# A change to a kernel

A Trainium2 kernel in Tile. Each change is traced through the code before it is run; then its result is given, and at the end why.

## The inputs

From the reference program:

~~~python
D_MODEL = 1024
BATCH = 1
SEQ = 512
DEPTH = 2
GRID_W = 64
CTX_LEN = 256
NORM_EPS = 1e-6
N_MOD = 6
POOL_WINDOWS = (2, 4, 8, 16)
POOL_GROUP = 64
POOL_WIDTH = POOL_GROUP * len(POOL_WINDOWS)
N_HEADS = 8
N_KV_HEADS = 2
HEAD_DIM = 64
Q_PER_KV = N_HEADS // N_KV_HEADS
ATTN_WIDTH = N_HEADS * HEAD_DIM
KV_WIDTH = N_KV_HEADS * HEAD_DIM
Q_BLOCK = 128
ROPE_THETA = 10000.0
HG_HEADS = 4
HG_DK = 64
HG_DV = 64
HG_WIDTH = HG_HEADS * HG_DK
HG_CHUNK = 16
D_FF = ((8 * D_MODEL + 3 * 256 - 1) // (3 * 256)) * 256
IN_SIZES = (POOL_WIDTH,
            ATTN_WIDTH, KV_WIDTH, KV_WIDTH,
            HG_WIDTH, HG_WIDTH,
            HG_WIDTH, HG_WIDTH,
            HG_WIDTH,
            D_MODEL, D_MODEL, D_MODEL)
IN_WIDTH = sum(IN_SIZES)
IN_SPLITS = tuple(int(s) for s in np.cumsum(IN_SIZES)[:-1])
kernel_name = "hybrid_pool_gqa_hgrn2_dit_trunk"
_drawn_inputs = setup_inputs
def setup_inputs(seed: int = 0) -> dict:
    key = jax.random.key(seed)
    ks = jax.random.split(key, 24)
    f32 = jnp.float32
    nrm = lambda k, shape, s: jax.random.normal(k, shape, f32) * s
    return {
        'x': nrm(ks[0], (BATCH, SEQ, D_MODEL), 1.0),
        'c': nrm(ks[1], (BATCH, D_MODEL), 1.0),
        'ctx': nrm(ks[2], (BATCH, CTX_LEN, D_MODEL), 1.0),
        'c_ctx': nrm(ks[3], (D_MODEL,), 1.0),
        'w_ada': nrm(ks[4], (DEPTH, D_MODEL, N_MOD * D_MODEL), 0.5 * D_MODEL ** -0.5),
        'b_ada': nrm(ks[5], (DEPTH, N_MOD * D_MODEL), 0.01),
        'norm1_w': 1.0 + nrm(ks[6], (DEPTH, D_MODEL), 0.02),
        'w_in': nrm(ks[7], (DEPTH, D_MODEL, IN_WIDTH), D_MODEL ** -0.5),
        'pool_w': nrm(ks[8], (DEPTH, len(POOL_WINDOWS), POOL_GROUP, POOL_GROUP), POOL_GROUP ** -0.5),
        'pool_scale': 1.0 + nrm(ks[9], (DEPTH, POOL_WIDTH), 0.1),
        'q_norm_w': 1.0 + nrm(ks[10], (DEPTH, HEAD_DIM), 0.02),
        'k_norm_w': 1.0 + nrm(ks[11], (DEPTH, HEAD_DIM), 0.02),
        'hg_lb_logits': nrm(ks[12], (DEPTH, 2, HG_WIDTH), 0.5),
        'hg_norm_w': 1.0 + nrm(ks[13], (DEPTH, HG_DV), 0.02),
        'w_branch_pool': nrm(ks[14], (DEPTH, POOL_WIDTH, D_MODEL), POOL_WIDTH ** -0.5),
        'w_branch_attn': nrm(ks[15], (DEPTH, ATTN_WIDTH, D_MODEL), ATTN_WIDTH ** -0.5),
        'w_branch_hg': nrm(ks[16], (DEPTH, HG_WIDTH, D_MODEL), HG_WIDTH ** -0.5),
        'w_out': nrm(ks[17], (DEPTH, D_MODEL, D_MODEL), D_MODEL ** -0.5),
        'norm2_w': 1.0 + nrm(ks[18], (DEPTH, D_MODEL), 0.02),
        'w_ffn_in': nrm(ks[19], (DEPTH, D_MODEL, 2 * D_FF), D_MODEL ** -0.5),
        'w_ffn_out': nrm(ks[20], (DEPTH, D_FF, D_MODEL), D_FF ** -0.5),
    }
def setup_inputs(seed=0):
    import zlib
    import numpy as np
    out = dict(_drawn_inputs(seed))
    spreads = {}
    factors = {'ctx': 5.298,
     'b_ada': 3.652,
     'norm1_w': 6.532,
     'pool_scale': 2.673,
     'q_norm_w': 8.0,
     'k_norm_w': 8.0,
     'hg_norm_w': 8.0,
     'norm2_w': 6.79}
    for name, (base, spread) in spreads.items():
        noise = np.random.default_rng([zlib.crc32(name.encode()), seed]).standard_normal(out[name].shape)
        drawn = base * np.exp(spread * noise) if base else spread * noise
        out[name] = jnp.asarray(drawn.astype(out[name].dtype))
    for name, factor in factors.items():
        out[name] = (out[name] * factor).astype(out[name].dtype)
    return out
~~~

## The kernel

This version passes the check below. Parts that the changes do not touch are left out, as marked.

~~~python
from collections import deque
from contextlib import ExitStack
from itertools import chain
import numpy as np
import concourse.bass as bass
import concourse.tile as tile
from concourse import mybir
from concourse._compat import with_exitstack
F32 = mybir.dt.float32
F32R = mybir.dt.float32r
U8 = mybir.dt.uint8
AF = mybir.ActivationFunctionType
ALU = mybir.AluOpType
AX = mybir.AxisListType
P = 128
D = 1024
KD = D // P
LC = 256
LX = 512
T = LC + LX
DEPTH = 2
EPS = 1e-6
NCH = T // P
DFF = 2816
NJ = DFF // P
JG = ((0, 8), (8, 7), (15, 7))
LEVELS = (1, 2, 4, 8, 16, 32, 64)
WINDOWS = (2, 4, 8, 16)
PADW = 800
PC0, PX0 = 8, 280
NB_ADA = 48
VECW = 48 + 8 + 8 + 2 + 1 + 1 + 1
O_B, O_N1, O_N2, O_PS, O_QN, O_KN, O_HN = 0, 48, 56, 64, 66, 67, 68
O_LB = DEPTH * VECW
PACE = {'hn': 3.5, 'gap': (6.4, 10.2), 'hg': (2.9, 2.6), 'att': (1.7, 1.5), 'head': (2.0, 0.6), 'last': (1.5, 1.2), 'tail': (7.0, 5.0)}
class Trunk:
    def __init__(self, ctx, tc, a):
        self.ctx, self.tc, self.nc, self.a = ctx, tc, tc.nc, a
        self.uid = 0
        self.fq = deque()
        self.side = deque()
        self.credit = 0.0
        self.ahead = 0
        self.pooled = []
        self.pend, self.after = iter(()), lambda: None
    def nm(self, s):
        self.uid += 1
        return f"{s}_{self.uid}"
    def t(self, pool, shape, dt, tag, bufs=None):
        kw = {} if bufs is None else {"bufs": bufs}
        return pool.tile(list(shape), dt, tag=tag, name=self.nm(tag), **kw)
    def pool(self, name, bufs=1, side=None):
        return self.tc.tile_pool(name=name, bufs=bufs, side=side)
    def queue(self, g):
        self.fq.append(g)
        return g
    def fill(self, us):
        self.side_step()
        self.credit += us
        while self.credit > 0 and self.fq:
            try:
                self.credit -= next(self.fq[0])
            except StopIteration:
                self.fq.popleft()
        self.credit = min(self.credit, 0.0)
    def side_step(self, all=False):
        while self.side:
            try:
                next(self.side[0])
                if not all:
                    return
            except StopIteration:
                self.side.popleft()
    def finish(self, g=None):
        while self.fq and (g is None or g in self.fq):
            for _ in self.fq[0]:
                pass
            self.fq.popleft()
        self.credit = 0.0
    @staticmethod
    def now(g):
        try:
            while True:
                next(g)
        except StopIteration as e:
            return e.value
    def setup(self):
        nc, tc, ctx = self.nc, self.tc, self.ctx
        self.cp = ctx.enter_context(self.pool("const"))
        self.hp = ctx.enter_context(self.pool("h"))
        self.wp = ctx.enter_context(self.pool("w", bufs=3))
        self.pa = ctx.enter_context(tc.tile_pool(name="pa", bufs=4, space=bass.MemoryType.PSUM))
        self.pgs = ctx.enter_context(ExitStack())
        self.pg = self.pgs.enter_context(tc.tile_pool(name="pg", bufs=2, space=bass.MemoryType.PSUM))
        self.wide = True
        self.dp = ctx.enter_context(tc.tile_pool(name="dr", bufs=1, space=bass.MemoryType.DRAM))
        cp = self.cp
        self.cact = self.t(cp, [P, KD, 32], F32, "cact")
        nc.sync.dma_start(out=self.cact, in_=self.a["cT"])
        nc.scalar.activation(self.cact, self.cact, AF.Silu)
        self.vec = self.t(cp, [P, DEPTH * VECW + 8], F32, "vec")
# ... lines 102 to 129 left out
        self.hnw = [self.t(cp, [P, 1], F32, f"hnw{l}") for l in range(DEPTH)]
        for l in range(DEPTH):
            nc.vector.tensor_scalar(out=self.hnw[l], in0=self.v(l, O_HN, 1), scalar1=0.5, scalar2=0.0, op0=ALU.mult, op1=ALU.add)
    def v(self, l, off, n):
        return self.vec[:, l * VECW + off:l * VECW + off + n]
    def ada_group(self, pool, l, fs, bufs, step):
        nc = self.nc
        n = 4 // len(fs)
        ps = self.t(self.pa, [P, P], F32, "att")
# ... lines 139 to 158 left out
        yield 0.2
    def mod_add(self, l, f0, n, src, nv):
        b = self.v(l, O_B, 48)[:, f0:f0 + n].unsqueeze(2).to_broadcast([P, n, nv])
        self.nc.vector.tensor_tensor(out=self.mod[l][:, f0:f0 + n, 0:nv], in0=src, in1=b, op=ALU.add)
    def mod_derive(self, l, f0, n, nv):
        i, d0 = f0 // 8, f0 % 8
        m = self.mod[l][:, f0:f0 + n, 0:nv]
        if i in (1, 4):
            w = self.v(l, O_N1 if i == 1 else O_N2, 8)[:, d0:d0 + n].unsqueeze(2).to_broadcast([P, n, nv])
            self.nc.vector.scalar_tensor_tensor(out=self.A[l][i // 4][:, d0:d0 + n, 0:nv], in0=m, scalar=1.0, in1=w, op0=ALU.add, op1=ALU.mult)
        if i == 2:
            self.nc.vector.tensor_scalar(out=self.g1h[l][:, d0:d0 + n, 0:nv], in0=m, scalar1=0.5, scalar2=0.0, op0=ALU.mult, op1=ALU.add)
    def ada_rows(self, pool, l):
# ... lines 172 to 176 left out
        for f in range(NB_ADA):
# ... lines 178 to 187 left out
            yield
    def with_ada(self, g):
        i = 0
        while True:
            try:
                yield next(g)
            except StopIteration as e:
                return e.value
            if i % 2 == 0:
                yield next(self.ada, 0.0)
            i += 1
    def load_w(self, src, shape, pool=None, tag=""):
        nc = self.nc
        pool = pool or self.wp
        with self.tc.high_priority(self.ahead):
            raw = self.t(self.wp, shape, F32, "raw", bufs=2)
            nc.sync.dma_start(out=raw, in_=src)
            hi = self.t(pool, shape, F32R, tag + "hi")
            nc.scalar.copy(hi, raw)
            lo = self.t(pool, shape, F32R, tag + "lo")
            nc.vector.tensor_sub(lo, raw, hi.bitcast(F32))
        return hi, lo
    def segs(self, full):
        return ((0, LC), (LC, T)) if full else ((LC, T),)
    def acc(self, segs):
        if self.wide:
            c0 = segs[0][0]
            return Acc([(c0, T, self.t(self.pg, [P, 1024], F32, "g")[:, 256 + c0:])])
        return Acc([(s0, s1, self.t(self.pg, [P, 512], F32, "g")[:, 0:s1 - s0]) for s0, s1 in segs])
    def mm3(self, ps, whi, wlo, xhi, xlo, segs, first, last):
        nc = self.nc
        for i, (w, x) in enumerate(((whi, xhi), (wlo, xhi), (whi, xlo))):
            for s0, s1 in segs:
                nc.tensor.matmul(ps.part(s0, s1), w, x[:, s0:s1], start=(first and i == 0), stop=(last and i == 2))
    def gemm_h(self, w, segs):
        hi, lo = w
        ps = self.acc(segs)
        for kk in range(KD):
            self.mm3(ps, hi[:, kk, :], lo[:, kk, :], self.h[0][kk], self.h[1][kk], segs, kk == 0, kk == KD - 1)
            yield 3 * sum(s1 - s0 for s0, s1 in segs) / 2370.0
        return ps
    def split(self, hi, lo, src):
        self.nc.scalar.copy(hi, src)
        self.nc.vector.tensor_sub(lo, src, hi.bitcast(F32))
    def rsqrt(self, out, ps, tmp, eng=None):
        nc = self.nc
        eng = eng or nc.vector
        nc.scalar.activation(out, ps, AF.Abs_reciprocal_sqrt, bias=self.eps)
        eng.scalar_tensor_tensor(out=tmp, in0=ps, scalar=EPS, in1=out, op0=ALU.add, op1=ALU.mult)
        eng.scalar_tensor_tensor(out=tmp, in0=tmp, scalar=-0.5, in1=out, op0=ALU.mult, op1=ALU.mult)
        eng.scalar_tensor_tensor(out=out, in0=tmp, scalar=1.5, in1=out, op0=ALU.add, op1=ALU.mult)
    def new_h(self):
        self.h = [[self.t(self.hp, [P, T], F32R, f"h{i}{d}") for d in range(KD)] for i in range(2)]
    def norm(self, x, A, B, g0, g1, pool, nb=4, order=range(KD)):
        nc = self.nc
        n = g1 - g0
        acc = self.t(pool, [P, n], F32, "nacc")
        for d in order:
            if d == order[0]:
                nc.scalar.activation(acc, x[d][:, g0:g1], AF.Square)
            else:
                sq = self.t(pool, [P, n], F32, "nsq", bufs=nb)
# ... lines 250 to 254 left out
        for s0, s1 in parts:
            ps = self.t(self.pa, [P, 512], F32, "att")
            o = slice(s0 - g0, s1 - g0)
            nc.tensor.matmul(ps[:, :s1 - s0], self.onesd, acc[:, o], start=True, stop=True)
            tmp = self.t(pool, [P, s1 - s0], F32, "nsq", bufs=nb)
            self.rsqrt(r[:, o], ps[:, :s1 - s0], tmp)
        yield
        hi, lo = self.h
        for d in range(KD):
            if d > 0 and d % 2 == 0:
                yield
            for s0, s1 in parts:
# ... lines 267 to 269 left out
                nc.scalar.activation(hi[d][:, s0:s1], tm, AF.Identity, bias=B[:, d, v:v + 1])
                if d % 2 == 0:
                    nc.vector.scalar_tensor_tensor(out=lo[d][:, s0:s1], in0=tm, scalar=B[:, d, v:v + 1], in1=hi[d][:, s0:s1].bitcast(F32), op0=ALU.add, op1=ALU.subtract)
                else:
                    nc.scalar.activation(tm, tm, AF.Identity, bias=B[:, d, v:v + 1])
                    nc.gpsimd.tensor_sub(lo[d][:, s0:s1], tm, hi[d][:, s0:s1].bitcast(F32))
    def headnorm(self, dst, src, c0, w, pool, tag, tagr):
        nc = self.nc
        sq = self.t(pool, [P, T], F32, tag, bufs=2 if tag == tagr else None)
        nc.scalar.activation(sq[:, c0:], src[:, c0:], AF.Square)
        self.fill(PACE['hn'])
        r = self.t(pool, [P, T], F32, tagr, bufs=2 if tag == tagr else None)
        for s0, s1 in self.segs(c0 == 0):
            ps = self.t(self.pa, [P, 512], F32, "att")
            n = s1 - s0
            nc.tensor.matmul(ps[:, :n], self.blk, sq[:, s0:s1], start=True, stop=True)
            self.rsqrt(r[:, s0:s1], ps[:, :n], sq[:, s0:s1])
        nc.vector.scalar_tensor_tensor(out=dst[:, c0:], in0=src[:, c0:], scalar=w, in1=r[:, c0:], op0=ALU.mult, op1=ALU.mult)
    def rope_lat(self, q, pool, tag):
        nc = self.nc
        sh = self.t(pool, [P, T], F32, tag, bufs=2)
        nc.vector.stream_shuffle(sh[:, LC:], q[:, LC:], [i ^ 16 for i in range(32)])
        nc.gpsimd.tensor_mul(sh[:, LC:], sh[:, LC:], self.rope[:, 1])
        nc.vector.tensor_mul(q[:, LC:], q[:, LC:], self.rope[:, 0])
        nc.vector.tensor_add(q[:, LC:], q[:, LC:], sh[:, LC:])
    def vproj(self, l, ws, side):
        nc = self.nc
        with self.pool("vw", side=side) as vp:
            hi = self.t(vp, [P, KD, 384], F32R, "vhi")
            lo = self.t(vp, [P, KD, 384], F32R, "vlo")
            for i in range(3):
                raw = self.t(self.wp, [P, KD, P], F32, "raw", bufs=2)
                with self.tc.high_priority(self.ahead):
                    nc.sync.dma_start(out=raw, in_=ws[i])
                    s = slice(i * P, i * P + P)
                    nc.scalar.copy(hi[:, :, s], raw)
                    nc.vector.tensor_sub(lo[:, :, s], raw, hi[:, :, s].bitcast(F32))
            for tt in (2, 3, 4, 5, 0, 1):
                ps = self.t(self.pa, [P, 512], F32, "att")
                c = slice(tt * P, tt * P + P)
                for kk in range(KD):
# ... lines 311 to 315 left out
                nc.scalar.copy(self.Vv[:, tt, :], ps[:, 256:384])
    def hgrn_proj(self, l, ws, full, hp, out):
        nc = self.nc
        c0 = 0 if full else LC
# ... lines 320 to 325 left out
        ps = yield from self.gemm_h(self.load_w(ws[2], [P, KD, P]), self.segs(full))
        q = self.t(hp, [P, T], F32, "hq")
        for s0, s1, a in ps:
            nc.scalar.copy(q[:, s0:s1], a)
        out.append(q)
    def hgrn(self, l, p, kkq, full, hp, bo):
        nc = self.nc
        c0 = 0 if full else LC
        ch0 = c0 // P
        F = PACE['hg'][l]
# ... lines 336 to 344 left out
        AT = self.t(hp, [P, 2, NCH, P], F32, "AT")
        def plain(X):
            return lambda ph, c: X[ph, c * P:(c + 1) * P]
        def pick(X, s0, n, h, ph=slice(0, P)):
            a = X[ph, 0, s0:s0 + n]
            return bass.AP(a.tensor, a.offset, [a.ap[0], (2 * h, n // (2 * h)), (T + h, 2), (1, h)])
# ... lines 351 to 365 left out
        K = self.t(hp, [P, T], F32, "K")
# ... lines 367 to 374 left out
        for li, h in enumerate(LEVELS):
# ... lines 376 to 378 left out
            def upd(X, e, s0, b):
                x = X[:, s0:].rearrange("p (n e h) -> p n e h", e=2, h=h)[:, :, e, :]
                n0 = s0 // (2 * h)
                nc.vector.tensor_tensor(out=x, in0=x, in1=b[:, n0:].unsqueeze(2).to_broadcast([P, nb - n0, h]), op=ALU.mult)
            def grow():
                upd(k[:, 0], 0, 0, two[:, 0, :, 1])
                upd(k[:, 1], 1, 0, two[:, 1, :, 0])
                upd(qq[:, 1], 1, c0, two[:, 0, :, 0])
                upd(qq[:, 0], 0, c0, two[:, 1, :, 1])
                nc.vector.tensor_mul(nxt, two[:, :, :, 0], two[:, :, :, 1])
            mk = self.masks[:, li, :].unsqueeze(1)
            K = self.t(hp, [P, T], F32, "K")
# ... lines 391 to 400 left out
        for dirn, src in ((0, k[:, 0]), (1, k[:, 1])):
# ... lines 402 to 408 left out
        for g in ((0, 2), (2, 4), (4, 5)):
            for dirn in range(2):
# ... lines 411 to 414 left out
                for i in range(*g):
                    c, nx = order[i], order[i + 1]
                    for hd in range(2):
# ... lines 418 to 420 left out
                        else:
                            nc.vector.scalar_tensor_tensor(out=st[ph, dirn, nx, ph], in0=st[ph, dirn, c, ph], scalar=dec[ph, dirn, c:c + 1], in1=pt[ph, i - g[0], ph], op0=ALU.mult, op1=ALU.add)
            self.fill(1.5)
        o = self.t(hp, [P, T], F32, "K")
        for g0 in range(ch0, NCH, 4):
            g = range(g0, min(g0 + 4, NCH))
            pt = self.t(self.pa, [P, 4, P], F32, "att")
            for i, c in enumerate(g):
                sl = slice(c * P, (c + 1) * P)
                nc.tensor.matmul(pt[:, i, :], st[:, 0, c, :], qq[:, 1, sl], start=True, stop=False)
                nc.tensor.matmul(pt[:, i, :], st[:, 1, c, :], qq[:, 0, sl], start=False, stop=False)
                for hd in range(2):
                    nc.tensor.matmul(pt[64 * hd:64 * hd + 64, i, :], self.Vt[:, c, p * P + 64 * hd:p * P + 64 * hd + 64], AT[:, hd, c, :], start=False, stop=True)
            n = len(g)
            nc.scalar.copy(o[:, g0 * P:(g0 + n) * P], pt[:, :n].rearrange("p c t -> p (c t)"))
        on = self.t(hp, [P, T], F32, "K")
        self.headnorm(on, o, c0, self.hnw[l], hp, "Q", "f")
        nc.vector.tensor_mul(on[:, c0:], on[:, c0:], self.hg_gate[p][:, c0:])
        self.split(bo[0][p][:, c0:], bo[1][p][:, c0:], on[:, c0:])
    def poolmix(self, l, t, w, full, pool):
        nc = self.nc
        ps = yield from self.gemm_h(self.load_w(w, [P, KD, P]), self.segs(full))
        u = self.t(pool, [P, PADW], F32, "pu", bufs=2)
        a2 = self.t(pool, [P, PADW], F32, "pa")
        a4 = self.t(pool, [P, PADW], F32, "pb")
        b = 0 if full else PX0 - 16
        n = PADW
        nc.gpsimd.memset(u[:, b:], 0.0)
        segs = (((0, LC), PC0), ((LC, T), PX0)) if full else (((LC, T), PX0),)
        for (s0, s1), o in segs:
            nc.scalar.copy(u[:, o:o + s1 - s0], ps.part(s0, s1))
        self.side.append(self.windows(t, u, a2, a4, b, full, segs, pool))
        sc = self.v(l, O_PS, 2)[:, t:t + 1]
        self.pooled.append((t, u, sc, segs))
    def windows(self, t, u, a2, a4, b, full, segs, pool):
# ... lines 456 to 474 left out
        for ph, s in halves:
            for (s0, s1), o in segs:
# ... lines 477 to 480 left out
                yield
    def poolout(self, t, bo):
        nc = self.nc
        t, u, sc, segs = self.pooled.pop(0)
        self.side_step(True)
        yield 1.3
        for (s0, s1), o in segs:
            m = s1 - s0
            pt = self.t(self.pa, [P, 512], F32, "att")
            nc.tensor.matmul(pt[:, :m], self.poolw[:, t, :], u[:, o:o + m], start=True, stop=True)
            nc.scalar.activation(bo[0][t][:, s0:s1], pt[:, :m], AF.Copy, scale=sc)
            nc.vector.scalar_tensor_tensor(out=bo[1][t][:, s0:s1], in0=pt[:, :m], scalar=sc, in1=bo[0][t][:, s0:s1].bitcast(F32), op0=ALU.mult, op1=ALU.subtract)
    def attn_setup(self, ap):
        nc = self.nc
        self.qs2 = [[self.t(ap, [P, T], F32R, f"qs2{i}{o}") for o in range(2)] for i in range(2)]
        self.kl = [[self.t(ap, [P, T], F32R, f"kl{kv}{o}") for o in range(2)] for kv in range(2)]
        for o in range(2):
            pl = slice(64 - 64 * o, 128 - 64 * o)
            for i in range(2):
                nc.gpsimd.memset(self.kl[i][o][pl, :].bitcast(F32), 1.0)
                nc.gpsimd.memset(self.qs2[i][o][pl, :].bitcast(F32), 0.0)
        self.m2 = self.t(ap, [P, 2, 32], F32, "m2")
        nc.gpsimd.memset(self.m2, 0.0)
        self.kv = [None, None]
    def attn_kv(self, kv, k, ap):
        nc = self.nc
        ko = slice(64 * kv, 64 * kv + 64)
        khh = self.t(ap, [P, T], F32R, f"khh{kv}")
        for o in (kv, 1 - kv):
            nc.scalar.copy(khh[64 * o:64 * o + 64, :], k[ko, :])
        for o in (kv, 1 - kv):
            nc.vector.tensor_sub(self.kl[kv][o][64 * o:64 * o + 64, :], k[ko, :], khh[ko, :].bitcast(F32))
        self.kv[kv] = khh
    def attn_max(self, p, q, full, ap):
        nc = self.nc
        c0 = 0 if full else LC
# ... lines 517 to 527 left out
        self.head = (s, mx)
# ... lines 529 to 551 left out
    def attn_rows(self, p, full):
        nc = self.nc
        c0 = 0 if full else LC
        q0 = c0 // P
        n, nr = NCH - q0, 2 * NCH
        pt = self.t(self.pa, [P, P], F32, "att")
        nc.tensor.transpose(pt[:64, :], self.m2.rearrange("p a b -> p (a b)"), self.ident)
        for o in range(2):
            b, r = 64 - 64 * o, 32 * o
            nc.vector.tensor_tensor(out=self.qs2[p % 2][o][b:b + nr, c0:].rearrange("p (a b) -> p a b", b=P), in0=pt[r:r + nr].unsqueeze(1).to_broadcast([nr, n, P]), in1=self.mneg[r:r + nr, q0:].unsqueeze(2).to_broadcast([nr, n, P]), op=ALU.mult)
        return self.head[0]
    def attn_pv(self, p, s, full, ap, oun, sm, hooks):
        nc = self.nc
        kv = p // 2
        khh, kl, s2 = self.kv[kv], self.kl[kv], self.qs2[p % 2]
        vs = slice(64 * kv, 64 * kv + 64)
        jobs = [(LC, T, (sk,)) for sk in range(NCH)]
        if full:
            jobs.append((0, LC, (0, 1)))
        es, pvs = {}, {}
        tot = self.t(ap, [P, 2, LX], F32, "tot")
        def score(i):
            s0, s1, sks = jobs[i]
            n = s1 - s0
            e = es[i] = self.t(ap, [P, 2, 512], F32, "e", bufs=3)
            for o in range(2):
                pst = self.t(self.pa, [P, 512], F32, "att")
                for u, sk in enumerate(sks):
                    kc = slice(sk * P, (sk + 1) * P)
                    nc.tensor.matmul(pst[:, u * n:(u + 1) * n], khh[:, kc], s[o][:, s0:s1], start=True, stop=False)
                    nc.tensor.matmul(pst[:, u * n:(u + 1) * n], kl[o][:, kc], s2[o][:, s0:s1], start=False, stop=True)
                nc.scalar.activation(e[:, o, :], pst, AF.Exp, scale=0.125)
            if s0 > 0 and i > 0:
                nc.vector.tensor_add(tot, es[0] if i == 1 else tot, e)
        def pair(out, w, i, n, start, stop):
            for u, sk in enumerate(jobs[i][2]):
                for o in range(2):
                    nc.tensor.matmul(out[64 * o:64 * o + 64, :n], w(sk), es[i][:, o, u * n:(u + 1) * n], start=(start and u == 0), stop=(stop and u == len(jobs[i][2]) - 1))
        def value(i):
            s0, s1, sks = jobs[i]
            n = s1 - s0
            if s0 not in pvs:
                pvs[s0] = self.t(self.pa, [P, 512], F32, "att")
            pv = pvs[s0]
            last = sks[-1] == (1 if s0 == 0 else NCH - 1)
            pair(pv, lambda sk: self.Vv[:, sk, vs], i, n, sks[0] == 0, last)
            if last:
                nc.scalar.copy(oun.get()[:, s0:s1], pv[:, :n])
            if s0 == 0:
                ps = self.t(self.pa, [P, 512], F32, "att")
                pair(ps, lambda sk: self.onesd[:, 0:64], i, n, True, True)
                nc.scalar.copy(sm.get()[:, s0:s1], ps[:, :n])
        score(0)
        hooks(0)
        score(1)
        for i in range(len(jobs)):
            hooks(i + 1)
            value(i)
            if i + 2 < len(jobs):
                score(i + 2)
        return tot
    def attention(self, l, k, qproj, full, ap, bo):
        c0 = 0 if full else LC
        F, FH, FL = PACE['att'][l], PACE['head'][l], PACE['last'][l]
        q = self.now(qproj(0))
        self.attn_kv(0, k, ap)
        self.fill(6.0)
        nxt = self.attn_max(0, q, full, ap)
        next(nxt)
        q = self.now(qproj(1))
        for _ in nxt:
            self.fill(0.6)
        self.fill(3.0)
        s = self.attn_rows(0, full)
        self.fill(3.0)
        late = iter(())
        for p in range(4):
            nxt = self.attn_max(p + 1, q, full, ap) if p < 3 else None
            hi, lo = bo[0][p], bo[1][p]
            oun = Lazy(lambda: self.t(ap, [P, T], F32, "ntmp", bufs=2))
            state = {}
            def hooks(i):
                if i > 0:
                    next(late, None)
                if i == 5:
                    self.now(late)
                if nxt is not None:
                    if i < 4:
                        next(nxt, None)
                        next(nxt, None)
                    elif i == 4:
                        for _ in nxt:
                            pass
                    elif i == 5:
                        state["s"] = self.attn_rows(p + 1, full)
                if i == 5 and p < 2:
                    state["q"] = self.now(qproj(p + 2))
                if i == 3 and p == 0:
                    self.attn_kv(1, k, ap)
                self.fill(F if nxt is not None else FL)
            sm = Lazy(lambda: self.t(ap, [P, T], F32, "sm"))
            tot = self.attn_pv(p, s, full, ap, oun, sm, hooks)
            late = self.attn_out(c0, oun.get(), tot, sm.get(), hi, lo)
            if p == 3:
                self.now(late)
            self.fill(FH)
            s, q = state.get("s"), state.get("q")
    def attn_out(self, c0, oun, tot, sm, hi, lo):
        nc = self.nc
        ps = self.t(self.pa, [P, 512], F32, "att")
        for o in range(2):
            nc.tensor.matmul(ps[64 * o:64 * o + 64, :], self.onesd[:, 0:64], tot[:, o, :], start=True, stop=True)
        nc.scalar.copy(sm[:, LC:], ps)
        yield
        for s0 in range(c0, T, 128):
            nc.vector.reciprocal(sm[:, s0:s0 + 128], sm[:, s0:s0 + 128])
            if c0 > 0 or s0 % 256 > 0:
                yield
        nc.vector.scalar_tensor_tensor(out=oun[:, c0:], in0=oun[:, c0:], scalar=1.0 / D, in1=sm[:, c0:], op0=ALU.mult, op1=ALU.mult)
        self.split(hi[:, c0:], lo[:, c0:], oun[:, c0:])
    def gate(self, w, full, pool):
        c0 = 0 if full else LC
        ps = yield from self.gemm_h(w, self.segs(full))
        t = self.t(pool, [P, T], F32, "tanh", bufs=2)
        for s0, s1, a in ps:
            self.nc.scalar.activation(t[:, s0:s1], a, AF.Tanh, scale=0.5)
        return t
    def branch(self, w, col, nk, bo, full):
        ps = self.acc(self.segs(full))
        hi, lo = w
        for kk in range(nk):
            self.mm3(ps, hi[:, kk, col:col + P], lo[:, kk, col:col + P], bo[0][kk], bo[1][kk], self.segs(full), kk == 0, kk == nk - 1)
            yield 3 * sum(s1 - s0 for s0, s1 in self.segs(full)) / 2370.0
        return ps
    def early_gates(self, ws, full, pool, ready):
        c0 = 0 if full else LC
        for d in range(KD):
            if ready.stop:
                return
            g = self.gate(self.load_w(ws[d], [P, KD, P]), full, pool)
            th = yield from g
            self.nc.sync.dma_start(out=ready.dr[d][:, c0:], in_=th[:, c0:])
            ready.n = d + 1
    def merge(self, ws, wsrc, nk, bo, full, pool, done, prev=None, ready=None):
        nc = self.nc
        c0 = 0 if full else LC
        per = 8 // nk
        wb = th = None
        for d in range(KD + 1):
            nth = None
            if d < KD and ready is not None and d < ready.n:
                nth = self.t(pool, [P, T], F32, "tanh", bufs=2)
                nc.sync.dma_start(out=nth[:, c0:], in_=ready.dr[d][:, c0:])
            elif d < KD:
                g = self.gate(self.load_w(ws[d], [P, KD, P]), full, pool)
                nth = yield from (g if d == 0 else self.with_ada(g))
            if d > 0:
                e = d - 1
                if e % per == 0:
                    wb = self.load_w(wsrc[e // per], [P, nk, P * per])
                y = self.t(pool, [P, T], F32, "ybuf", bufs=1 if ready is None else 2)
                if prev is not None:
                    nc.sync.dma_start(out=y[:, c0:], in_=prev[e][:, c0:])
                ps = yield from self.with_ada(self.branch(wb, (e % per) * P, nk, bo, full))
                t = y if prev is None else th
                for s0, s1, a in ps:
                    nc.vector.scalar_tensor_tensor(out=t[:, s0:s1], in0=th[:, s0:s1], scalar=1.0, in1=a, op0=ALU.add, op1=ALU.mult)
                if prev is not None:
                    nc.gpsimd.tensor_add(y[:, c0:], y[:, c0:], th[:, c0:])
                done(e, y)
            th = nth
    def layer(self, l, full, pre):
        nc, tc = self.nc, self.tc
        near, far = ("left", "right") if full else ("right", "left")
        c0 = 0 if full else LC
        segs = self.segs(full)
        W = self.a["w_in"][l]
        with tc.manual_schedule(engines={mybir.EngineType.SP}) if full else ExitStack():
            gates = pre([W[p] for p in range(2)])
        mp = tc.tile_pool(name=f"mp{l}", bufs=1, side=near)
# ... lines 732 to 735 left out
        hgp = tc.tile_pool(name=f"hg{l}", bufs=1, side=near)
        hg = hgp.__enter__()
        self.poolw = self.t(hg, [P, 2, P], F32, "poolw")
        nc.gpsimd.dma_start(out=self.poolw, in_=self.a["pool_w"][l])
        self.hg_gate = [self.t(hg, [P, T], F32, f"hgate{p}") for p in range(2)]
        for t, ps in zip(self.hg_gate, gates):
# ... lines 742 to 755 left out
        hwp = QP(hws.enter_context(tc.tile_pool(name=f"hw{l}", bufs=1, side=near)))
        kkq = [[], []]
        self.now(self.hgrn_proj(l, [W[i] for i in (5, 6, 7)], full, hwp, kkq[0]))
# ... lines 759 to 761 left out
        mgp = tc.tile_pool(name=f"mg{l}", bufs=1, side=far)
# ... lines 763 to 771 left out
        def spill(i):
            return lambda d, y: nc.sync.dma_start(out=ydr[i][d][:, c0:], in_=y[:, c0:])
        self.ada = iter(())
        def swap():
            pps.close()
            if full:
                ap = pps.enter_context(self.pool("ada1", side=far))
                self.ada = chain.from_iterable(self.ada_group(ap, 0, (f,), 7, KD // 2) for f in range(16, 48, 4))
            yield 0.0
# ... lines 781 to 785 left out
        self.finish()
        assert next(self.ada, None) is None
        pps.close()
        hws.close()
        hgp.__exit__(None, None, None)
        bap = tc.tile_pool(name=f"ba{l}", bufs=1, side=near)
        bae = bap.__enter__()
        bo_a = [[self.t(bae, [P, T], F32R, f"boa{i}{t}") for t in range(4)] for i in range(2)]
        atp = tc.tile_pool(name=f"at{l}", bufs=1, side=near)
        at = atp.__enter__()
        self.attn_setup(at)
        self.queue(self.merge([W[26 + d] for d in range(KD)], self.a["w_bh"][l], 2, bo_h, full, mge, spill(1), ydr[0]))
        ready = Ready([self.t(self.dp, [P, T], F32, f"tdr{d}") for d in range(KD)])
        self.queue(self.early_gates([W[34 + d] for d in range(KD)], full, mge, ready))
        k = self.t(at, [P, T], F32, "sm")
        ps = self.now(self.gemm_h(self.load_w(W[21], [P, KD, P]), self.segs(True)))
        for s0, s1, a in ps:
            nc.scalar.copy(k[:, s0:s1], a)
        self.headnorm(k, k, 0, self.v(l, O_KN, 1), at, "ntmp", "ntmp")
        self.rope_lat(k, at, "ntmp")
        def qproj(i):
            q = self.t(at, [P, T], F32, "q")
            ps = yield from self.gemm_h(self.load_w(W[22 + i], [P, KD, P]), segs)
            for s0, s1, a in ps:
                nc.scalar.copy(q[:, s0:s1], a)
            self.headnorm(q, q, c0, self.v(l, O_QN, 1), at, "ntmp", "ntmp")
            self.rope_lat(q, at, "ntmp")
            return q
        self.attention(l, k, qproj, full, at, bo_a)
        self.fill(PACE['tail'][l])
        ready.stop = True
        self.finish()
        atp.__exit__(None, None, None)
        mgp.__exit__(None, None, None)
        yp = tc.tile_pool(name=f"y{l}", bufs=1, side=far)
        ype = yp.__enter__()
        yh = [[self.t(ype, [P, T], F32R, f"y{i}{d}") for d in range(KD)] for i in range(2)]
        adp = ExitStack()
        ymp = adp.enter_context(self.pool(f"ym{l}", side=far))
        for c in self.merge([W[34 + d] for d in range(KD)], self.a["w_ba"][l], 4, bo_a, full, ymp,
                            lambda d, y: self.split(yh[0][d][:, c0:], yh[1][d][:, c0:], y[:, c0:]), ydr[1], ready):
            pass
        adp.close()
        bap.__exit__(None, None, None)
        mp.__exit__(None, None, None)
        xpool = tc.tile_pool(name=f"xr{l}", bufs=1, side=near)
# ... lines 832 to 836 left out
        npool = tc.tile_pool(name=f"n{l}", bufs=1, side=near)
# ... lines 838 to 841 left out
        with self.pool(f"u{l}", side=far) as up:
            adap = ExitStack()
            ada = iter(())
            for g, (j0, nj) in enumerate(JG):
# ... lines 846 to 879 left out
                else:
                    for d in range(KD):
# ... lines 882 to 885 left out
                        for s0, s1 in segs:
                            self.resid(x[d], self.mod[l][:, 40:48, :], d, ps.part(s0, s1), s0, s1)
                        if not full and g == len(JG) - 1:
                            nc.sync.dma_start(out=self.a["out"][:, d], in_=x[d][:, LC:])
        return x, xpool, norms, npool
    def gemm_part(self, ws, outs, tg, half=False):
        nc = self.nc
        wo = list(zip(ws, outs))
        order = [(kk, x) for kk in range(KD) for x in wo]
        if half:
            order = order[:len(order) // 2]
            for i in range(0, len(wo), 2):
                order += [(kk, x) for kk in range(KD // 2, KD) for x in wo[i:i + 2]]
        for kk, ((hi, lo), o) in order:
            if True:
                for i, (w, x) in enumerate(((hi, 0), (lo, 0), (hi, 1))):
                    nc.tensor.matmul(o, w[:, kk, :], self.h[x][kk][:, tg[0]:tg[1]], start=(kk == 0 and i == 0), stop=(kk == KD - 1 and i == 2))
    def first_tiles(self, ws, groups, norms, segs):
        accs = []
        for i in range(len(ws)):
            if i < 2 or not self.wide:
                accs.append(self.acc(segs))
            else:
                accs.append(Acc([(s0, s1, self.t(self.pa, [P, 512], F32, "att")[:, 0:s1 - s0]) for s0, s1 in segs]))
        def outs(i, tg):
            return accs[i].part(*tg)
        n = len(ws)
        self.gemm_part(ws[:2], [outs(i, groups[0]) for i in range(2)], groups[0])
        next(norms)
        self.gemm_part(ws[2:], [outs(i, groups[0]) for i in range(2, n)], groups[0])
        for _ in norms:
            pass
        self.gemm_part(ws, [outs(i, groups[1]) for i in range(n)], groups[1], True)
        return accs
    def grouped(self, groups, wload, nk, src, x, g, A, B, pool, side):
        norms = []
        ws = {}
        keep = 4 if nk == KD else 3
        kept = [d for d in range(KD) if not 2 <= d < 2 + keep][-3:] + list(range(2, 2 + keep))
        with self.pool(self.nm("wc"), side=side) as wc:
# ... lines 926 to 950 left out
    def resid(self, x, g, d, ps, s0, s1):
        v = 1 if s0 == 0 else 0
        self.nc.vector.scalar_tensor_tensor(out=x[:, s0:s1], in0=ps, scalar=g[:, d, v:v + 1], in1=x[:, s0:s1], op0=ALU.mult, op1=ALU.add)
    def run(self):
        nc, tc = self.nc, self.tc
        with tc.manual_schedule(engines={mybir.EngineType.PE}):
            self.body()
    def body(self):
# ... lines 959 to 961 left out
        def start(wsrc):
            def half(n):
                for _ in range(n):
                    for g in gs:
                        next(g)
            with ExitStack() as st:
# ... lines 968 to 977 left out
                for i in range(4):
                    ag = self.ada_group(ap, 0, (2 * i, KD + 2 * i), 12, KD)
                    next(ag)
                    if i > 0:
                        half(2)
                    self.now(ag)
                    if i == 0:
                        gs = [self.gemm_h(self.load_w(w, [P, KD, P]), self.segs(True)) for w in wsrc]
                    next(n, None)
                half(1)
                return [self.now(g) for g in gs]
        x, xpool, n, npool = self.layer(0, True, start)
        xdr = [self.t(self.dp, [P, T], F32, f"xdr{d}") for d in range(KD)]
        for d in range(KD):
            nc.sync.dma_start(out=xdr[d][:, LC:], in_=x[d][:, LC:])
        self.xsrc = xdr
        def second(wsrc):
            self.pgs.close()
            self.pg = self.pgs.enter_context(tc.tile_pool(name="pg1", bufs=4, space=bass.MemoryType.PSUM))
            self.wide = False
            ps = [self.acc(self.segs(False)) for _ in wsrc]
            self.gemm_part([self.load_w(w, [P, KD, P]) for w in wsrc], [p.part(LC, T) for p in ps], (LC, T))
            self.pend = n
            self.after = lambda: (npool.__exit__(None, None, None), xpool.__exit__(None, None, None))
            return ps
        _, xpool1, _, npool1 = self.layer(1, False, second)
        npool1.__exit__(None, None, None)
        xpool1.__exit__(None, None, None)
class Acc:
    def __init__(self, parts):
        self.parts = parts
    def __iter__(self):
        return iter(self.parts)
    def part(self, s0, s1):
        for p0, p1, ap in self.parts:
            if p0 <= s0 and s1 <= p1:
                return ap[:, s0 - p0:s1 - p0]
class Ready:
    def __init__(self, dr):
        self.dr, self.n, self.stop = dr, 0, False
class Lazy:
    def __init__(self, make):
        self.make, self.tile = make, None
    def get(self):
        if self.tile is None:
            self.tile = self.make()
        return self.tile
class QP:
    BUFS = {"K": 2}
    def __init__(self, pool):
        self.pool = pool
    def tile(self, shape, dt, tag=None, name=None, bufs=None):
        return self.pool.tile(shape, dt, tag=tag, name=name, bufs=bufs or self.BUFS.get(tag, 1))
@with_exitstack
def kernel_body(ctx: ExitStack, tc: tile.TileContext, aps: dict):
    Trunk(ctx, tc, aps).run()
GRID_W = 64
IN_SIZES = (256, 512, 128, 128, 256, 256, 256, 256, 256, 1024, 1024, 1024)
def _in_order():
    off = np.concatenate([[0], np.cumsum(IN_SIZES)]) // P
    pool, q, k, v, hq, hi, zf, zb, hgate, gp, ga, gh = (int(o) for o in off[:-1])
    o = [hgate, hgate + 1, hi, hi + 1, v, zf, zb, hq, pool, pool + 1, zf + 1, zb + 1, hq + 1]
    o += [gp + d for d in range(8)] + [k] + [q + i for i in range(4)]
    o += [gh + d for d in range(8)] + [ga + d for d in range(8)]
    return o
def _tiles(w, kk, width):
    L, K, N = w.shape
    return np.ascontiguousarray(w.reshape(L, kk, P, N // width, width).transpose(0, 3, 2, 1, 4))
def _feat(v):
    L, N = v.shape
    return v.reshape(L, N // P, P).transpose(2, 0, 1)
# ... lines 1049 to 1081 left out
def _pack(x, c, ctx, c_ctx, w_ada, b_ada, norm1_w, w_in, pool_w, pool_scale, q_norm_w, k_norm_w, hg_lb_logits,
          hg_norm_w, w_branch_pool, w_branch_attn, w_branch_hg, w_out, norm2_w, w_ffn_in, w_ffn_out):
    f = np.float32
    A = {}
# ... lines 1086 to 1116 left out
def kernel(**inputs):
# ... lines 1118 to 1122 left out
    for name, a in packed.items():
        arrays[f"in_{name}_dram"] = a
        aps[name] = nc.dram_tensor(f"in_{name}_dram", a.shape, mybir.dt.from_np(a.dtype), kind="ExternalInput").ap()
    aps["out"] = nc.dram_tensor("out_0_dram", (P, KD, LX), F32, kind="ExternalOutput").ap()
# ... lines 1127 to 1132 left out
~~~

## The check

Each version is built for the chip and then run in the instruction-level simulator with its race detector on. The run must end, and the outputs must be finite and agree with the reference within bounds. A version can fail by a data race, a semaphore race, a deadlock, NaN or inf, wrong values, a read of memory that it has not written, or a refusal by the build. The simulator fills memory that was never written with NaN and refuses most reads of bytes that still belong to an earlier tile. Tile gives a tile its slot at its first write; tiles of one tag take their slots in the order in which the code first writes them, while other ready work may be reordered; a deadlock over slots is found when the kernel is built.

## Change 1, to the kernel above

~~~diff
--- before.py
+++ after.py
@@ -32,7 +32,7 @@
 VECW = 48 + 8 + 8 + 2 + 1 + 1 + 1
 O_B, O_N1, O_N2, O_PS, O_QN, O_KN, O_HN = 0, 48, 56, 64, 66, 67, 68
 O_LB = DEPTH * VECW
-PACE = {'hn': 3.5, 'gap': (6.4, 10.2), 'hg': (2.9, 2.6), 'att': (1.7, 1.5), 'head': (2.0, 0.6), 'last': (1.5, 1.2), 'tail': (7.0, 5.0)}
+PACE = {'hn': 3.5, 'gap': (6.4, 10.2), 'hg': (2.9, 2.6), 'att': (2.4, 2.2), 'head': (1.5, 1.0), 'last': (1.0, 0.8), 'tail': (7.0, 5.0)}
 class Trunk:
     def __init__(self, ctx, tc, a):
         self.ctx, self.tc, self.nc, self.a = ctx, tc, tc.nc, a
@@ -91,8 +91,7 @@
         self.wp = ctx.enter_context(self.pool("w", bufs=3))
         self.pa = ctx.enter_context(tc.tile_pool(name="pa", bufs=4, space=bass.MemoryType.PSUM))
         self.pgs = ctx.enter_context(ExitStack())
-        self.pg = self.pgs.enter_context(tc.tile_pool(name="pg", bufs=2, space=bass.MemoryType.PSUM))
-        self.wide = True
+        self.banks(True)
         self.dp = ctx.enter_context(tc.tile_pool(name="dr", bufs=1, space=bass.MemoryType.DRAM))
         cp = self.cp
         self.cact = self.t(cp, [P, KD, 32], F32, "cact")
@@ -207,6 +206,12 @@
             lo = self.t(pool, shape, F32R, tag + "lo")
             nc.vector.tensor_sub(lo, raw, hi.bitcast(F32))
         return hi, lo
+    def banks(self, wide):
+        self.pgs.close()
+        self.pg = self.pgs.enter_context(self.tc.tile_pool(name=self.nm("pg"), bufs=2 if wide else 3, space=bass.MemoryType.PSUM))
+        if not wide:
+            self.pv = self.pgs.enter_context(self.tc.tile_pool(name=self.nm("pv"), bufs=1, space=bass.MemoryType.PSUM))
+        self.wide = wide
     def segs(self, full):
         return ((0, LC), (LC, T)) if full else ((LC, T),)
     def acc(self, segs):
@@ -219,13 +224,18 @@
         for i, (w, x) in enumerate(((whi, xhi), (wlo, xhi), (whi, xlo))):
             for s0, s1 in segs:
                 nc.tensor.matmul(ps.part(s0, s1), w, x[:, s0:s1], start=(first and i == 0), stop=(last and i == 2))
-    def gemm_h(self, w, segs):
-        hi, lo = w
-        ps = self.acc(segs)
-        for kk in range(KD):
-            self.mm3(ps, hi[:, kk, :], lo[:, kk, :], self.h[0][kk], self.h[1][kk], segs, kk == 0, kk == KD - 1)
-            yield 3 * sum(s1 - s0 for s0, s1 in segs) / 2370.0
+    def product(self, w, xs, nk, segs, take=None):
+        ps = None
+        for part in (segs,) if self.wide or take is None else [(x,) for x in segs]:
+            ps = self.acc(part)
+            for kk in range(nk):
+                self.mm3(ps, w[0][kk], w[1][kk], xs[0][kk], xs[1][kk], part, kk == 0, kk == nk - 1)
+                yield 3 * sum(s1 - s0 for s0, s1 in part) / 2370.0
+            for x in ps if take is not None else ():
+                take(*x)
         return ps
+    def gemm_h(self, w, segs, take=None):
+        return self.product([[x[:, kk, :] for kk in range(KD)] for x in w], self.h, KD, segs, take)
     def split(self, hi, lo, src):
         self.nc.scalar.copy(hi, src)
         self.nc.vector.tensor_sub(lo, src, hi.bitcast(F32))
@@ -273,21 +283,21 @@
                 else:
                     nc.scalar.activation(tm, tm, AF.Identity, bias=B[:, d, v:v + 1])
                     nc.gpsimd.tensor_sub(lo[d][:, s0:s1], tm, hi[d][:, s0:s1].bitcast(F32))
-    def headnorm(self, dst, src, c0, w, pool, tag, tagr):
-        nc = self.nc
-        sq = self.t(pool, [P, T], F32, tag, bufs=2 if tag == tagr else None)
+    def headnorm(self, dst, src, c0, w, scratch):
+        nc = self.nc
+        sq = scratch(0)
         nc.scalar.activation(sq[:, c0:], src[:, c0:], AF.Square)
         self.fill(PACE['hn'])
-        r = self.t(pool, [P, T], F32, tagr, bufs=2 if tag == tagr else None)
+        r = scratch(1)
         for s0, s1 in self.segs(c0 == 0):
             ps = self.t(self.pa, [P, 512], F32, "att")
             n = s1 - s0
             nc.tensor.matmul(ps[:, :n], self.blk, sq[:, s0:s1], start=True, stop=True)
             self.rsqrt(r[:, s0:s1], ps[:, :n], sq[:, s0:s1])
         nc.vector.scalar_tensor_tensor(out=dst[:, c0:], in0=src[:, c0:], scalar=w, in1=r[:, c0:], op0=ALU.mult, op1=ALU.mult)
-    def rope_lat(self, q, pool, tag):
-        nc = self.nc
-        sh = self.t(pool, [P, T], F32, tag, bufs=2)
+    def rope_lat(self, q, scratch):
+        nc = self.nc
+        sh = scratch(0)
         nc.vector.stream_shuffle(sh[:, LC:], q[:, LC:], [i ^ 16 for i in range(32)])
         nc.gpsimd.tensor_mul(sh[:, LC:], sh[:, LC:], self.rope[:, 1])
         nc.vector.tensor_mul(q[:, LC:], q[:, LC:], self.rope[:, 0])
@@ -434,7 +444,7 @@
             n = len(g)
             nc.scalar.copy(o[:, g0 * P:(g0 + n) * P], pt[:, :n].rearrange("p c t -> p (c t)"))
         on = self.t(hp, [P, T], F32, "K")
-        self.headnorm(on, o, c0, self.hnw[l], hp, "Q", "f")
+        self.headnorm(on, o, c0, self.hnw[l], lambda i: self.t(hp, [P, T], F32, "Qf"[i]))
         nc.vector.tensor_mul(on[:, c0:], on[:, c0:], self.hg_gate[p][:, c0:])
         self.split(bo[0][p][:, c0:], bo[1][p][:, c0:], on[:, c0:])
     def poolmix(self, l, t, w, full, pool):
@@ -591,7 +601,7 @@
             s0, s1, sks = jobs[i]
             n = s1 - s0
             if s0 not in pvs:
-                pvs[s0] = self.t(self.pa, [P, 512], F32, "att")
+                pvs[s0] = self.t(self.pv, [P, 512], F32, "pv")
             pv = pvs[s0]
             last = sks[-1] == (1 if s0 == 0 else NCH - 1)
             pair(pv, lambda sk: self.Vv[:, sk, vs], i, n, sks[0] == 0, last)
@@ -602,11 +612,13 @@
                 pair(ps, lambda sk: self.onesd[:, 0:64], i, n, True, True)
                 nc.scalar.copy(sm.get()[:, s0:s1], ps[:, :n])
         score(0)
-        hooks(0)
+        hooks(0, 0)
+        hooks(0, 1)
         score(1)
         for i in range(len(jobs)):
-            hooks(i + 1)
+            hooks(i + 1, 0)
             value(i)
+            hooks(i + 1, 1)
             if i + 2 < len(jobs):
                 score(i + 2)
         return tot
@@ -630,25 +642,24 @@
             hi, lo = bo[0][p], bo[1][p]
             oun = Lazy(lambda: self.t(ap, [P, T], F32, "ntmp", bufs=2))
             state = {}
-            def hooks(i):
-                if i > 0:
+            def hooks(i, half):
+                if i > 0 and half == 0:
                     next(late, None)
-                if i == 5:
+                if (i, half) == (5, 0):
                     self.now(late)
                 if nxt is not None:
-                    if i < 4:
+                    if (i, half) < (4, 1) and i + half != 1 or (i, half) == (1, 0):
                         next(nxt, None)
-                        next(nxt, None)
-                    elif i == 4:
+                    elif (i, half) == (4, 1):
                         for _ in nxt:
                             pass
-                    elif i == 5:
+                    elif (i, half) == (5, 0):
                         state["s"] = self.attn_rows(p + 1, full)
-                if i == 5 and p < 2:
+                if (i, half) == (5, 1) and p < 2:
                     state["q"] = self.now(qproj(p + 2))
-                if i == 3 and p == 0:
+                if (i, half) == (3, 1) and p == 0:
                     self.attn_kv(1, k, ap)
-                self.fill(F if nxt is not None else FL)
+                self.fill(0.5 * (F if nxt is not None else FL))
             sm = Lazy(lambda: self.t(ap, [P, T], F32, "sm"))
             tot = self.attn_pv(p, s, full, ap, oun, sm, hooks)
             late = self.attn_out(c0, oun.get(), tot, sm.get(), hi, lo)
@@ -671,18 +682,13 @@
         self.split(hi[:, c0:], lo[:, c0:], oun[:, c0:])
     def gate(self, w, full, pool):
         c0 = 0 if full else LC
-        ps = yield from self.gemm_h(w, self.segs(full))
-        t = self.t(pool, [P, T], F32, "tanh", bufs=2)
-        for s0, s1, a in ps:
-            self.nc.scalar.activation(t[:, s0:s1], a, AF.Tanh, scale=0.5)
-        return t
-    def branch(self, w, col, nk, bo, full):
-        ps = self.acc(self.segs(full))
-        hi, lo = w
-        for kk in range(nk):
-            self.mm3(ps, hi[:, kk, col:col + P], lo[:, kk, col:col + P], bo[0][kk], bo[1][kk], self.segs(full), kk == 0, kk == nk - 1)
-            yield 3 * sum(s1 - s0 for s0, s1 in self.segs(full)) / 2370.0
-        return ps
+        t = Lazy(lambda: self.t(pool, [P, T], F32, "tanh", bufs=2))
+        def take(s0, s1, a):
+            self.nc.scalar.activation(t.get()[:, s0:s1], a, AF.Tanh, scale=0.5)
+        yield from self.gemm_h(w, self.segs(full), take)
+        return t.get()
+    def branch(self, w, col, nk, bo, full, take):
+        return self.product([[x[:, kk, col:col + P] for kk in range(nk)] for x in w], bo, nk, self.segs(full), take)
     def early_gates(self, ws, full, pool, ready):
         c0 = 0 if full else LC
         for d in range(KD):
@@ -712,10 +718,10 @@
                 y = self.t(pool, [P, T], F32, "ybuf", bufs=1 if ready is None else 2)
                 if prev is not None:
                     nc.sync.dma_start(out=y[:, c0:], in_=prev[e][:, c0:])
-                ps = yield from self.with_ada(self.branch(wb, (e % per) * P, nk, bo, full))
                 t = y if prev is None else th
-                for s0, s1, a in ps:
+                def take(s0, s1, a):
                     nc.vector.scalar_tensor_tensor(out=t[:, s0:s1], in0=th[:, s0:s1], scalar=1.0, in1=a, op0=ALU.add, op1=ALU.mult)
+                yield from self.with_ada(self.branch(wb, (e % per) * P, nk, bo, full, take))
                 if prev is not None:
                     nc.gpsimd.tensor_add(y[:, c0:], y[:, c0:], th[:, c0:])
                 done(e, y)
@@ -793,28 +799,32 @@
         bo_a = [[self.t(bae, [P, T], F32R, f"boa{i}{t}") for t in range(4)] for i in range(2)]
         atp = tc.tile_pool(name=f"at{l}", bufs=1, side=near)
         at = atp.__enter__()
+        self.banks(False)
         self.attn_setup(at)
         self.queue(self.merge([W[26 + d] for d in range(KD)], self.a["w_bh"][l], 2, bo_h, full, mge, spill(1), ydr[0]))
         ready = Ready([self.t(self.dp, [P, T], F32, f"tdr{d}") for d in range(KD)])
         self.queue(self.early_gates([W[34 + d] for d in range(KD)], full, mge, ready))
         k = self.t(at, [P, T], F32, "sm")
-        ps = self.now(self.gemm_h(self.load_w(W[21], [P, KD, P]), self.segs(True)))
-        for s0, s1, a in ps:
-            nc.scalar.copy(k[:, s0:s1], a)
-        self.headnorm(k, k, 0, self.v(l, O_KN, 1), at, "ntmp", "ntmp")
-        self.rope_lat(k, at, "ntmp")
+        self.now(self.gemm_h(self.load_w(W[21], [P, KD, P]), self.segs(True), lambda s0, s1, a: nc.scalar.copy(k[:, s0:s1], a)))
+        def early(i):
+            return self.t(at, [P, 2, 512], F32, "e", bufs=3).rearrange("p a b -> p (a b)")[:, 0:T]
+        def later(i):
+            return self.t(at, [P, T], F32, "ntmp", bufs=2)
+        self.headnorm(k, k, 0, self.v(l, O_KN, 1), early)
+        self.rope_lat(k, later)
         def qproj(i):
+            scratch = early if i == 0 else later
             q = self.t(at, [P, T], F32, "q")
-            ps = yield from self.gemm_h(self.load_w(W[22 + i], [P, KD, P]), segs)
-            for s0, s1, a in ps:
-                nc.scalar.copy(q[:, s0:s1], a)
-            self.headnorm(q, q, c0, self.v(l, O_QN, 1), at, "ntmp", "ntmp")
-            self.rope_lat(q, at, "ntmp")
+            yield from self.gemm_h(self.load_w(W[22 + i], [P, KD, P]), segs, lambda s0, s1, a: nc.scalar.copy(q[:, s0:s1], a))
+            self.headnorm(q, q, c0, self.v(l, O_QN, 1), scratch)
+            self.rope_lat(q, scratch)
             return q
         self.attention(l, k, qproj, full, at, bo_a)
         self.fill(PACE['tail'][l])
         ready.stop = True
         self.finish()
+        if full:
+            self.banks(True)
         atp.__exit__(None, None, None)
         mgp.__exit__(None, None, None)
         yp = tc.tile_pool(name=f"y{l}", bufs=1, side=far)
@@ -903,7 +913,7 @@
     def first_tiles(self, ws, groups, norms, segs):
         accs = []
         for i in range(len(ws)):
-            if i < 2 or not self.wide:
+            if i < (2 if self.wide else 3):
                 accs.append(self.acc(segs))
             else:
                 accs.append(Acc([(s0, s1, self.t(self.pa, [P, 512], F32, "att")[:, 0:s1 - s0]) for s0, s1 in segs]))
@@ -992,9 +1002,7 @@
             nc.sync.dma_start(out=xdr[d][:, LC:], in_=x[d][:, LC:])
         self.xsrc = xdr
         def second(wsrc):
-            self.pgs.close()
-            self.pg = self.pgs.enter_context(tc.tile_pool(name="pg1", bufs=4, space=bass.MemoryType.PSUM))
-            self.wide = False
+            self.banks(False)
             ps = [self.acc(self.segs(False)) for _ in wsrc]
             self.gemm_part([self.load_w(w, [P, KD, P]) for w in wsrc], [p.part(LC, T) for p in ps], (LC, T))
             self.pend = n
~~~

### Trace

1. Hunks in order.
 - `PACE`: three tuples change, so only `fill` amounts move.
 - `setup` calls `banks(True)`. `banks` closes `pgs` and opens `pg` (2 wide or 3 narrow slots), plus `pv` when narrow.
 - `product` replaces the loops in `gemm_h` and `branch`, adding a `take` callback and one segment at a time when narrow.
 - `headnorm` and `rope_lat` take a `scratch` function. `hgrn` passes tags "Q" and "f".
 - `attn_pv` puts `pvs` in `self.pv`, tag "pv", and hooks come in halves.
 - `hooks(i, half)` redistributes the steps of `nxt`, `attn_rows`, `qproj` and `attn_kv`.
 - `gate`, `branch` and `merge` consume through `take`.
 - `layer` calls `banks(False)` before `attn_setup` and `banks(True)` after `finish` if full. k and q(0) scratch moves to tag "e".
 - `first_tiles` takes 3 `pg` tiles when narrow; `second` calls `banks(False)`.

2. PSUM space. `pa` has 4 slots of [P,512] F32, 2048 bytes each, so 4 banks. Wide `pg` is 2 x 4096 bytes = 4 banks. Narrow is 3 + 1 = 4 banks. Both totals are 8, and the Trainium skill's PSUM page gives 8 banks of 2 KiB per partition. The first `self.pgs.close()` acts on an empty `ExitStack`. A closed stack accepts `enter_context` again, as the old `second` already required. `self.nm` gives fresh names.

3. Is an accumulator live when the pools swap? Before `banks(False)` in `layer`, `self.finish()` drains `fq` and the assert proves `self.ada` empty; queued merges start later. Before `banks(True)`, `ready.stop = True` and `self.finish()` run every queued generator to its end. `attention` ends with `self.now(late)` at p = 3. In `second`, the printed `resid` calls precede it, and the pending norm `n` uses `self.pa`. No printed accumulator spans a swap.

4. `product`. Wide: the iterable is `(segs,)`, one trip. `acc` returns one part (0,768), and `take(0, 768, a)` covers what the old loop covered. Narrow with take and full: trips are `((0,256),)` and `((256,768),)`. Each makes one tile, runs kk = 0..nk - 1 with start at kk = 0, i = 0 and stop at kk = nk - 1, i = 2, then calls `take` before the next `acc`. `ps.part(s0, s1)` matches exactly. Narrow with `take` None keeps all its segments and returns `ps`, as `hgrn_proj` and `poolmix` expect. `for x in ps if take is not None else ()` parses as a conditional iterable.

5. `gemm_h` is no longer a generator, so `self.h` is bound at the call. Could that bind an older list? Calls inside `gate`, `qproj`, `hgrn_proj` and `poolmix` happen in a running generator just before iteration. In `start`, `gs` is built at i == 0 and run by `half(2)` at i = 1. `new_h` would have to run between these to matter; lines 959-961 and 968-977 are left out. Each list element is a tile whose slice is taken later in `mm3`, so binding before the write is harmless. The call that replaces the list is unseen, which leaves a small residue.

6. Do 3 narrow `pg` slots suffice? In attention a half-run `fq` item holds 1 tile, since segments go one by one. `self.now(qproj(p + 2))` holds 1 more. That is 2 of 3. In `second`, the two gate tiles use 2; layer 0 also held both wide slots until the tanh of `hg_gate`, so the shared code demands no third before it. A layer 1 projection over both segments without take would use 2, and a following one waits on copies already issued. FFN lines 846-879 and `grouped` are left out. `first_tiles` narrow with 4 weights takes 3 `pg` plus 1 "att", leaving 3 "att" slots for `norms`.

7. `pv`, one slot. Layer 0 jobs 0..5 share the tile for s0 = 256. `value(5)` has sk = 5 = `NCH - 1`, so `last` is true and `nc.scalar.copy(oun.get()...)` reads it. `value(6)` then first-writes a second tile, waiting on that copy, which waits on nothing later. The next p repeats this. The two `o` halves write partitions 0-63 and 64-127: separate quadrants, so by the Trainium skill's PSUM page one half's `first_mm` does not clear the other's bits.

8. Hook count. The condition reads `(A and B) or C`. Taken: (0,0), (1,0), (1,1), (2,0), (2,1), (3,0), (3,1), (4,0), which is 8 single steps, the old number. (0,1) falls through to nothing. (4,1) exhausts `nxt`, and (5,0) calls `attn_rows`, after `self.head` is set. Layer 1 has 6 jobs and reaches (6,1), so `state["s"]` is set there too. `qproj` at (5,1) rewrites tag "q" after the readers in `nxt` finished at (4,1).

9. Slots of "ntmp", 2 buffers. `oun` of p-1 is last read by `late`, finished by `self.now(late)` at (5,0). `qproj` at (5,1) writes `sq`, `r`, then `sh`, whose slot is freed by `rsqrt`. `oun` of p is first written in `value(5)`, after `hooks(6,0)`. The order is clean. For "sm": k is last read by `attn_kv(1, k, ap)` at (3,1), while `sm.get()` first writes in `value(6)` or in `late` of p = 0.

10. "tot" has one slot. Can `score(1)` of p wait on a reader issued later? The reader is the matmul in `attn_out`, issued by `next(late, None)` at (1,0), after `score(1)`. The PE instructions of `score(1)` do not touch `tot`; only the Vector add waits. What PE executes before that reader is `score(0)`, fills and `score(1)`, none needing the new `tot`. Nothing was inserted after `score(1)` and before (1,0), so there is no cycle.

11. "e" as scratch. `early` makes the same [P,2,512] tile, viewed flat and cut to 768 columns: no added space. k uses e1, e2; q(0) uses e3, e4, e5, where e4 waits for e1, whose last use is in `rsqrt`. `sq[:, c0:]` is written before the matmul reads; `r[:, s0:s1]` before the final multiply; `sh[:, LC:]` by the shuffle. Later `score` writes all 512 columns of both halves: n = 512 for one sk, or 2 x 256 for the ctx job. No NaN leftover is read. `score(i + 2)` needs the slot of `es[i-1]`, whose value matmuls precede it.

12. `gate`: `t.get()` creates the tile at the first take, and both segments fill 0..767 before the return. In `merge`, `take` closes over `t` and `th`; it runs inside `yield from`, before `th = nth`. Its sole PSUM input is `a`. The subsequent `gpsimd.tensor_add` touches only SBUF. Tag "tanh" holds `th` and `nth`, two of two.

13. Pacing. Smaller or larger credit changes how many items of `fq` run. `ready.n` may vary from 0 to 8, and `merge` tests `d < ready.n`, recomputing the rest. `"Qf"[i]` yields the old tags.

14. Weighing. No printed line shows a fault. The riskiest new access is the single "pv" slot together with the pool swap; `nc.scalar.copy(oun.get()[:, s0:s1], pv[:, :n])` and `self.finish()` close it. Residual risk lies in unseen users of narrow `pg` in `grouped` and the FFN lines, and the early `self.h` binding. The forecast is a pass.

Verdict before the run: it passes the check (chance of passing: 85 in 100).

### Result

The version passed the check. It also gave the right result on a Trainium2 chip.

## Why change 1 passed

A near version deadlocked:

~~~text
DeadlockException: Deadlock detected!
Tile hi_2356_14803 (needed by I-14804, InstTensorCopy from kernel.py::205) is waiting for a slot of tag 'hi' of pool 'w' (bufs=3); all of that tag's slots are held by hi_2323_14524, hi_2326_14530, hi_2329_14536.
Tile g_2337_14549 (needed by I-14609, InstMatmult from kernel.py::919) is waiting for a slot of tag 'g' of pool 'pg_1845' (bufs=3); all of that tag's slots are held by g_2334_14546, g_2335_14547, g_2336_14548.
Tile raw_2366_14870 (needed by I-14871, InstDMACopy from kernel.py::203) is waiting for a slot of tag 'raw' of pool 'w' (bufs=2); all of that tag's slots are held by raw_2355_14801, raw_2358_14807.
[cut]
~~~

From that version to this one (the hunks that bear on the fault; 5 others are left out):

~~~diff
--- before.py
+++ after.py
@@ -921,5 +914,5 @@
         accs = []
         for i in range(len(ws)):
-            if i < 2 or not self.wide:
+            if i < (2 if self.wide else 3):
                 accs.append(self.acc(segs))
             else:
~~~

The easiest place to break was `first_tiles` in layer 1. `banks(False)` gives narrow `pg` only 3 slots, one having gone to `pv`, while the pool that `second` used to open had `bufs=4`. Four weights are likely in flight there (the call sits in left-out lines of `layer`). `gemm_part` runs the first group over every accumulator before any is finished, so none can be released early.

The near version kept `if i < 2 or not self.wide`, so all the accumulators came from `pg`. Its message fits: `g_2337_14549`, needed by matmul I-14609, waits for tag 'g' with bufs=3, held by `g_2334_14546`, `g_2335_14547` and `g_2336_14548`. The four consecutive uids point to the four `self.acc(segs)` calls. The matmul instructions are kept in program order (`manual_schedule` on PE), so the holders' later matmuls queue behind the blocked one. The stuck `hi` and `raw` tiles are likely followers.

The passing version has `if i < (2 if self.wide else 3)`: the fourth accumulator comes from `pa`, tag "att", leaving 3 of its 4 slots for the `norms` work. The deciding rule, that a tile waits until a slot of its tag is free, is in the message; the counts are in the code.

The trace in hindsight. The forecast was right. Step 6 decided it: "takes 3 `pg` plus 1 "att"" is the line the near version lacked, though step 14 named the "pv" slot and the pool swap as riskiest instead. A false statement: step 1, "k and q(0) scratch moves to tag "e"". For k only the `headnorm` scratch moves; `self.rope_lat(k, later)` stays on "ntmp", as the e1, e2 count in step 11 implies. The recounts of banks (4 + 4), of single steps of `nxt` (8) and of "e" tiles (2, then 3) hold. Steps 5 and 6 leaned on left-out lines, and step 8 on unseen `attn_max`; the pass settles for this build that the unseen `pg` users fit and the early `self.h` binding is harmless. The chip run was reported right separately.

To carry over. When a change takes a slot away from a PSUM tag, count every function that holds several accumulators of that tag at once, including those outside the part being tuned, and check that the surplus goes to a pool with free slots.
